# A change to a kernel

A Trainium2 kernel in Tile. Each change is traced through the code before it is run; then its result is given, and at the end why.

## The inputs

From the reference program:

~~~python
D_MODEL = 1024
BATCH = 1
SEQ = 256
DEPTH = 2
GRID_W = 64
CTX_LEN = 256
EPS = 1e-6
ROPE_BASE = 10000.0
ATTN_BLOCK = 128
A_HEADS = 4
A_DK = 128
A_DV = 128
A_WIDTH = A_HEADS * A_DK
HGRN_CHUNK = 16
B_HEADS = 4
B_HALF = 64
B_DV = 2 * B_HALF
B_WIDTH = B_HEADS * B_DV
EVEN_IN = 5 * A_WIDTH + 3 * B_WIDTH
C_HEADS = 16
C_KV_HEADS = 4
C_HEAD_DIM = 64
C_WINDOW = 128
ODD_IN = (C_HEADS + 2 * C_KV_HEADS) * C_HEAD_DIM
N_EXPERTS = 16
N_GROUPS = 4
EXPERTS_PER_GROUP = N_EXPERTS // N_GROUPS
TOP_K = 2
D_EXPERT = 1024
MOE_BLOCK = 128
N_EVEN = (DEPTH + 1) // 2
N_ODD = DEPTH // 2
F32 = jnp.float32
HEAD_DIM = 64
ATT_HEADS = D_MODEL // HEAD_DIM
ATT_WIDTH = ATT_HEADS * HEAD_DIM
ROT_DIM = HEAD_DIM // 4
ROPE_THETA = 500000.0
DILATED_PATTERNS = ((128, 1), (512, 4), (2048, 16))
MAX_REACH = 2048
Q_BLOCK = 128
SSM_WIDTH = D_MODEL // 2
SSM_GROUP = 16
SSM_GROUPS = SSM_WIDTH // SSM_GROUP
SSM_STATE = 64
POOL_WIDTH = 2 * D_MODEL
POOL_WINDOWS = (2, 4, 8, 16)
RMS_EPS = 1e-6
def setup_inputs(seed=0):
    out = dict(first_inputs(seed))
    for name, value in second_inputs(seed + 1).items():
        if name != "x":
            out[name + "_2"] = value
    return out
def setup_inputs(seed=0):
    import zlib
    import numpy as np
    out = dict(_drawn_inputs(seed))
    spreads = {}
    factors = {'hgrn_lb_logits': 8.0,
     'hgrn_onorm_g': 3.212,
     'swa_sink': 8.0,
     'ssm_a_re_2': 200.0,
     'ssm_glu_b_2': 8.0,
     'ssm_a_im_2': 33.768,
     'ssm_log_dt_2': 39.192,
     'ssm_b_re_2': 46.664,
     'ssm_b_im_2': 46.32,
     'ssm_c_re_2': 47.344,
     'ssm_c_im_2': 46.896}
    for name, (base, spread) in spreads.items():
        noise = np.random.default_rng([zlib.crc32(name.encode()), seed]).standard_normal(out[name].shape)
        drawn = base * np.exp(spread * noise) if base else spread * noise
        out[name] = __import__('jax').numpy.asarray(drawn.astype(out[name].dtype))
    for name, factor in factors.items():
        out[name] = (out[name] * factor).astype(out[name].dtype)
    return out
~~~

## The kernel

This version passes the check below. Parts that the changes do not touch are left out, as marked.

~~~python
import math
from contextlib import ExitStack
import numpy as np
import concourse.bass as bass
import concourse.tile as tile
from concourse import mybir
from concourse._compat import with_exitstack
from concourse.bass import ds
F32 = mybir.dt.float32
F32R = mybir.dt.float32r
BF16 = mybir.dt.bfloat16
I32 = mybir.dt.int32
# ... lines 13 to 16 left out
P = 128
D = 1024
NE = 16
# ... lines 20 to 36 left out
    same = (i[:, None] // CH) == (i[None, :] // CH)
# ... lines 38 to 76 left out
class Kern:
    NW = 14
    def __init__(self, ctx, tc, a, out, dbg=None):
# ... lines 80 to 82 left out
        self.R = ctx.enter_context(tc.tile_pool(name="R", bufs=1))
        self.W = ctx.enter_context(tc.tile_pool(name="W", bufs=self.NW))
        self.hl = ctx.enter_context(tc.tile_pool(name="hl", bufs=3))
# ... lines 86 to 95 left out
        at = 0
# ... lines 97 to 102 left out
        on = C.tile([P, P], BF16, name="ones_b")
# ... lines 104 to 141 left out
    def split(self, v, perm=False):
        nc = self.nc
        k, c = v.shape[1], v.shape[2]
        h = self.hl.tile([P, 1024], F32R, name="wh", tag="wh")[:, :k * c].rearrange("p (k c) -> p k c", k=k)
        l = self.hl.tile([P, 1024], F32R, name="wl", tag="wl")[:, :k * c].rearrange("p (k c) -> p k c", k=k)
# ... lines 147 to 158 left out
    def rows(self, W, K, c0, cn=512, perm=False):
# ... lines 160 to 175 left out
    def feat(self, outs, W, K, c0, x, xs, cn=512, perm=False, chk=False):
# ... lines 177 to 181 left out
    def tokm(self, outs, W, K, c0, x, ts, cn=512, chk=False):
# ... lines 183 to 187 left out
    def rsqrt(self, v, shape):
# ... lines 189 to 194 left out
        for _ in range(3):
# ... lines 196 to 263 left out
        W = self.a["ada_w"][layer]
# ... lines 265 to 302 left out
    def mod_row(self, layer, r, v, tag, bufs=2, pool=None):
# ... lines 304 to 329 left out
    def router_prep(self, layer, NT):
# ... lines 331 to 349 left out
        self.XG = [self.W.tile([P, 2, D], F32, name="xg", tag="w") for _ in range(nr)]
        self.rss = self.C.tile([P, NT, 2], F32, name="rss", tag="rss", bufs=1)
        self.NT = NT
# ... lines 353 to 372 left out
        nc, ps, wk, NT = self.nc, self.ps, self.wk, self.NT
# ... lines 374 to 391 left out
    def layer0(self):
        nc, tc, a = self.nc, self.tc, self.a
        with ExitStack() as st:
# ... lines 395 to 398 left out
            hu = [[self.unit("hT%s%d" % (s, i), F32R) for i in range(2)] for s in "hl"]
# ... lines 400 to 408 left out
            for _ in self.ada_group(0, 0):
# ... lines 410 to 431 left out
            def acc2(tag):
                return [ps.tile([P, 512], F32, name="mm", tag=tag, bufs=4 if tag == "up" else 2) for _ in range(2)]
# ... lines 434 to 446 left out
            Y = [self.R.tile([P, D], F32, name="Y", tag="big", bufs=5) for _ in range(4)]
# ... lines 448 to 638 left out
        on = wk.tile([P, P], F32, name="ong", bufs=1)
# ... lines 640 to 703 left out
    def route(self, NT, CB):
# ... lines 705 to 812 left out
        R=dict(idx=idx,wts=wts,cnt=cnt,mxi=mxi,ex=ex,pl=pl,inn=inn,tokf=tokf,wrow=wrow,oh=oh_)
# ... lines 814 to 824 left out
    def ffn(self, layer, NT, CB, rs, after, side=None):
        nc, tc, a = self.nc, self.tc, self.a
        wg, wu, wd = a["moe_w_gate"][layer], a["moe_w_up"][layer], a["moe_w_down"][layer]
        with ExitStack() as st:
# ... lines 829 to 833 left out
            self.ygb = 6 if big else 2
# ... lines 835 to 855 left out
            R = self.route(NT, CB)
# ... lines 857 to 869 left out
            def add_ps(t, c, o):
                f = wk.tile([P, 512], F32, name="fs", tag="yg", bufs=self.ygb)
# ... lines 872 to 874 left out
            over = lambda: self.overflow(NT, CB, wg, wu, wd, h2d, R, self.K, add1)
            if big:
                self.run_moe(NT, wg, wu, wd, h2d, yd, R, add, add_ps, over, after)
            else:
                self.run_small(NT, wg, wu, wd, R, add_ps, over, after, side)
    def gather(self, CB, h2d, idx, e, slot):
        nc, w, ps, ident = self.nc, self.wk, self.ps, self.ident
        if CB == 128:
            u = self.xu[slot % 2]
            xh, xl = u[:, 0], u[:, 1]
            xg = w.tile([P, D], F32, name="xg", tag="yg", bufs=self.ygb)
            nc.gpsimd.indirect_dma_start(out=xg[:], out_offset=None, in_=h2d[:, :], in_offset=bass.IndirectOffsetOnAxis(ap=idx[:, e:e + 1], axis=0))
            for q in range(2):
                tp = ps.tile([P, 4, P], F32, name="tp", tag="tp", bufs=self.tpb)
                for c in range(4):
                    nc.tensor.transpose(tp[:, c, :], xg[:, (q * 4 + c) * P:(q * 4 + c + 1) * P], ident)
                self.split_evac(xh[:, q * 4:q * 4 + 4, :], xl[:, q * 4:q * 4 + 4, :], tp)
            return (xh, xl)
        xT = w.tile([P, 8, CB], F32, name="xT", tag="xT", bufs=2)
        xg = w.tile([P, 512], F32, name="xg", tag="yg", bufs=self.ygb)
        nc.gpsimd.indirect_dma_start(out=xg[:], out_offset=None, in_=h2d.rearrange("t (h c) -> (t h) c", h=2), in_offset=bass.IndirectOffsetOnAxis(ap=idx[:, e:e + 1], axis=0))
        tp = ps.tile([P, 4, P], F32, name="tp", tag="tp", bufs=self.tpb)
        for c in range(4):
            nc.tensor.transpose(tp[:, c, :], xg[:, c * P:(c + 1) * P], ident)
        nc.vector.tensor_copy(xT.rearrange("p (h c) s -> p c h s", h=2), tp.rearrange("p c (h s) -> p c h s", h=2))
        return xT
    def mm(self, CB, out, x, load):
        nc = self.nc
        for k0 in range(0, 8, 2):
            v = load(k0)
            for k in range(k0, k0 + 2):
                if CB == 128:
                    h, l = self.split(v[:, k - k0:k - k0 + 1])
                    for f in range(2):
                        cs = slice(f * 512, (f + 1) * 512)
                        self.mm3(out[:, f], x[0][:, k], x[1][:, k], h[:, 0, cs], l[:, 0, cs], k == 0, k == 7)
                else:
                    for f in range(2):
                        nc.tensor.matmul(out[f * 64:f * 64 + 64, :], x[:, k, :], v[:, k - k0, f * 512:(f + 1) * 512], start=(k == 0), stop=(k == 7))
    def gu(self, CB, xT, lg, lu):
        nc, w, ps = self.nc, self.wk, self.ps
        shp = [P, 2, 512] if CB == 128 else [P, 512]
        nb = 1
        G = ps.tile(shp, F32, name="G", tag="G", bufs=nb)
        self.mm(CB, G, xT, lg)
        s = w.tile(shp, F32, name="s", tag="s", bufs=1 if CB == 128 else 2)
        U = ps.tile(shp, F32, name="U", tag="U", bufs=nb)
        if CB == 128:
            for h in range(2):
                self.last_a = nc.scalar.activation(s[:, h], G[:, h], AF.Silu).ins
            self.mm(CB, U, xT, lu)
            for h in range(2):
                self.last_v = nc.vector.tensor_tensor(s[:, h], s[:, h], U[:, h], op=OP.mult).ins
        else:
            nc.scalar.activation(s, G, AF.Silu)
            self.mm(CB, U, xT, lu)
            self.last_v = nc.vector.tensor_tensor(s, s, U, op=OP.mult).ins
        return s
    def down(self, CB, s, ld, store, slot):
        nc, w, ps, ident = self.nc, self.wk, self.ps, self.ident
        if CB == 128:
            u = self.hu[slot % 2]
            hT = (u[:, 0], u[:, 1])
            for q in range(2):
                tp = ps.tile([P, 4, P], F32, name="tp", tag="tp", bufs=self.tpb)
                for c in range(4):
                    nc.tensor.transpose(tp[:, c, :], s[:, q, c * P:(c + 1) * P], ident)
                self.split_evac(hT[0][:, q * 4:q * 4 + 4, :], hT[1][:, q * 4:q * 4 + 4, :], tp)
        else:
            hT = w.tile([P, 8, CB], F32, name="hTe", tag="hTe", bufs=2)
            tp = ps.tile([P, 4, P], F32, name="tp", tag="tp", bufs=self.tpb)
            for c in range(4):
                nc.tensor.transpose(tp[:, c, :], s[:, c * P:(c + 1) * P], ident)
            nc.vector.tensor_copy(hT.rearrange("p (h c) s -> p c h s", h=2), tp.rearrange("p c (h s) -> p c h s", h=2))
        shp = [P, 2, 512] if CB == 128 else [P, 512]
        Y = ps.tile(shp, F32, name="Y", tag="Y", bufs=1)
        self.mm(CB, Y, hT, ld)
        if store is None:
            return Y
        y = w.tile(shp, F32, name="y", tag="yg", bufs=self.ygb)
        if CB == 128:
            nc.vector.tensor_copy(y[:, 0], Y[:, 0])
            nc.scalar.copy(y[:, 1], Y[:, 1])
        else:
            nc.vector.tensor_copy(y, Y)
        store(y)
    def run_moe(self, NT, wg, wu, wd, h2d, yd, R, add, add_ps, over, after):
        nc, tc, w, ps, CB = self.nc, self.tc, self.wk, self.ps, P
        ld = lambda W: (lambda k: self.wload(W, k, 2, 0, D))
# ... lines 964 to 971 stand in the diff
            if e == NE - 1:
                with tc.issue_after(self.last_a):
                    for t, y in zip(order, got):
                        for r in range(2):
                            nc.scalar.mul(y[:, r], y[:, r], R["ws"][:, r, t:t + 1])
                        add(t, y)
            if e + 1 < NE:
# ... lines 979 to 987 stand in the diff
            nc.vector.tensor_scalar(ohT[:, t], self.K["iota"], f, None, op0=OP.is_equal)
        yh = [self.hl.tile([P, 1024], F32R, name="yh", tag="wh")[:, :512] for _ in range(2)]
        yl = [self.hl.tile([P, 1024], F32R, name="yl", tag="wl")[:, :512] for _ in range(2)]
# ... lines 991 to 996 stand in the diff
                nc.tensor.matmul(o[:, c], ohT[:, t], yh[c], start=True, stop=False)
                nc.tensor.matmul(o[:, c], ohT[:, t], yl[c], start=False, stop=True)
            for c in range(2):
                add_ps(t, c, o[:, c])
    def run_small(self, NT, wg, wu, wd, R, add_ps, over, after, side=None):
        nc, w, ps, CB = self.nc, self.wk, self.ps, 64
        ld = lambda W: (lambda k: self.wload(W, k, 2, 0, D))
        acc = [[ps.tile([P, 512], F32, name="acc", tag="acc", bufs=2 * NT) for _ in range(2)] for _ in range(NT)]
        tokt = w.tile([P, NT, NE], F32, name="tokt", tag="tokt", bufs=1)
        for t in range(NT):
            nc.vector.tensor_scalar(tokt[:, t], R["tokf"], -float(P * t), None, op0=OP.add)
        def rows(e):
            tp = ps.tile([P, 8, CB], F32, name="xp", tag="tp", bufs=self.tpb)
            for k in range(8):
                for i in range(3):
                    for t in range(NT):
                        nc.tensor.matmul(tp[:, k, :], self.hb[t][i][:, k * P:(k + 1) * P], R["oh"][:, t, e, :CB],
                                         start=(i == 0 and t == 0), stop=(i == 2 and t == NT - 1))
            xT = w.tile([P, 8, CB], F32, name="xT", tag="xT", bufs=2)
            self.last_v = nc.vector.tensor_copy(xT, tp).ins
            return xT
        def sums(e, Y):
            ohT = w.tile([P, NT, P], F32R, name="ohT", tag="ohT", bufs=2)
            for t in range(NT):
                nc.vector.tensor_scalar(ohT[:, t], self.K["iota"], tokt[:, t, e:e + 1], None, op0=OP.is_equal)
            yh = w.tile([P, 512], F32R, name="yh", tag="yh", bufs=2)
            yl = w.tile([P, 512], F32R, name="yl", tag="yl", bufs=2)
            wr = R["wrow"][:, e:e + 1]
            nc.scalar.mul(yh, Y, wr)
            nc.vector.scalar_tensor_tensor(yl, Y, wr, yh.bitcast(F32), op0=OP.mult, op1=OP.subtract)
            def f():
                for y in (yh, yl):
                    for t in range(NT):
                        for c in range(2):
                            r = slice(64 * c, 64 * c + 64)
                            nc.tensor.matmul(acc[t][c], ohT[r, t], y[r], start=(e == 0 and y is yh), stop=(e == NE - 1 and y is yl))
            return f
# ... lines 1034 to 1041 stand in the diff
                while self.side_step(side):
                    pass
            s = self.gu(CB, xT, ld(wg[e]), ld(wu[e]))
            if pend:
                pend()
            for _ in range(2):
                if side and 0 < e < NE - 1:
                    self.side_step(side)
# ... lines 1050 to 1055 stand in the diff
            for c in range(2):
                add_ps(t, c, acc[t][c])
    def side_step(self, side):
        with self.tc.issue_after(self.last_v):
            return next(side, True) is None
    def overflow(self, NT, CB, wg, wu, wd, h2d, R, consts, add):
        nc,w,tc=self.nc,self.wk,self.tc
        CO=NT*P-CB; nb=CO//CB
        mreg=nc.values_load(R['mxi'][:1,0:1],min_val=0,max_val=NT*P)
        with tc.If(mreg>CB):
            tabo=tc.dram_tile([NE*CO,1],I32,name="tabo%d"%CB); ydo=tc.dram_tile([NE*CO,D],F32,name="ydo%d"%CB)
            z=w.tile([P,D],F32,name="zo",tag="yg",bufs=self.ygb)
            nc.vector.memset(z,0.0)
            for i in range(NE*CO//P): nc.sync.dma_start(ydo[i*P:(i+1)*P,:],z)
            zi=w.tile([P,NE*CO//P],I32,name="zi",tag="zi",bufs=1)
            nc.vector.memset(zi,0)
            nc.sync.dma_start(tabo.rearrange("(p c) one -> p (c one)",p=P),zi)
            tok=w.tile([P,4],I32,name="tok",tag="tok",bufs=1)
            nc.gpsimd.iota(tok,pattern=[[P,4]],base=0,channel_multiplier=1)
            o=w.tile([P,2,NT],F32,name="dof",tag="dof",bufs=1)
            nc.vector.scalar_tensor_tensor(o,R['ex'],float(CO),R['pl'],op0=OP.mult,op1=OP.add)
            nc.vector.scalar_tensor_tensor(o,R['inn'],float(BIG),o,op0=OP.mult,op1=OP.add)
            do=w.tile([P,2,NT],I32,name="do",tag="do",bufs=1)
            nc.vector.tensor_scalar(do,o,-float(CB),None,op0=OP.add)
            for r in range(2):
                for t in range(NT):
                    nc.gpsimd.indirect_dma_start(out=tabo[:,:],out_offset=bass.IndirectOffsetOnAxis(ap=do[:,r,t:t+1],axis=0),
                        in_=tok[:,t:t+1],in_offset=None,bounds_check=NE*CO-1,oob_is_err=False)
            self.ou=[self.unit("ou%d"%i) for i in range(4)]
            with tc.For_i(0,NE) as e:
                creg=nc.values_load(R['cnt'][:1,ds(e,1)],min_val=0,max_val=NT*P)
                with tc.For_i(0,nb) as b:
                    with tc.If(creg>(b+1)*CB):
                        self.block(CB,CO,e,b,wg,wu,wd,h2d,ydo,tabo,consts)
            for t in range(NT):
                f=None
                for r in range(2):
                    y=w.tile([P,D],F32,name="yg",tag="yg",bufs=self.ygb)
                    nc.vector.memset(y,0.0)
                    nc.gpsimd.indirect_dma_start(out=y[:],out_offset=None,in_=ydo[:,:],in_offset=bass.IndirectOffsetOnAxis(ap=do[:,r,t:t+1],axis=0),bounds_check=NE*CO-1,oob_is_err=False)
                    if r==0:
                        f=y
                        nc.vector.tensor_scalar(f,y,R['wts'][:,r,t:t+1],None,op0=OP.mult)
                    else:
                        nc.vector.scalar_tensor_tensor(f,y,R['wts'][:,r,t:t+1],f,op0=OP.mult,op1=OP.add)
                add(t,f)
    def block(self, CB, CO, e, b, wg, wu, wd, h2d, yd, tab, consts):
        nc, w = self.nc, self.wk
        ix = w.tile([P, 1], I32, name="ixo", tag="ixo", bufs=1)
        r0 = e * CO + b * CB
        if CB == 128:
            nc.gpsimd.dma_start(ix, tab[ds(r0, CB), :])
        else:
            nc.gpsimd.dma_start(ix[:64], tab[ds(r0, 64), :])
            nc.gpsimd.dma_start(ix[64:], tab[ds(r0, 64), :])
            nc.vector.tensor_scalar(ix, ix, 2.0, self.K['half'], op0=OP.mult, op1=OP.add)
        def ld(W):
            V = W.rearrange("e (k p) c -> e p k c", p=P)
            def f(k):
                v = self.ou[k // 2].rearrange("p (k c) -> p k c", k=2)
                nc.sync.dma_start(v, V[ds(e, 1), :, k:k + 2, :].rearrange("e p k c -> p (e k) c"))
                return v
            return f
        xT = self.gather(CB, h2d, ix, 0, 0)
        s = self.gu(CB, xT, ld(wg), ld(wu))
        def st(y):
            if CB == 128:
                nc.gpsimd.dma_start(yd[ds(r0, CB), :], y.rearrange("p h c -> p (h c)"))
            else:
                for h in range(2):
                    nc.gpsimd.dma_start(yd[ds(r0, 64), h * 512:(h + 1) * 512], y[h * 64:h * 64 + 64, :])
        self.down(CB, s, ld(wd), st, 0)
    def fetch(self, t, R, yd):
        u = self.W.tile([P, 2, D], F32, name="yg", tag="w")
        for r in range(2):
            self.nc.gpsimd.indirect_dma_start(out=u[:, r], out_offset=None, in_=yd[:, :],
                                              in_offset=bass.IndirectOffsetOnAxis(ap=R["dest"][:, r, t:t + 1], axis=0))
        return u
    def units1(self):
        v4 = lambda t: t.rearrange("p (k c) -> p k c", k=8)
# ... lines 1136 to 1139 left out
    def layer1(self):
        nc, tc, a = self.nc, self.tc, self.a
        with ExitStack() as st:
# ... lines 1143 to 1160 left out
            up = [ps.tile([P, 512], F32, name="mm", tag="up", bufs=4) for _ in range(4)]
# ... lines 1162 to 1177 left out
            def queries(s):
                b = [ps.tile([P, 2, 256], F32, name="qb", tag="mm", bufs=2) for _ in range(2)]
# ... lines 1180 to 1187 left out
            def attend(s, t):
                pT = [self.W.tile([P, 4, 4, P], F32, name="pT", tag="w") for _ in range(2)]
# ... lines 1190 to 1236 left out
            for c in range(2):
                cs = slice(c * 512, (c + 1) * 512)
                o = [ps.tile([P, 512], F32, name="mm", tag="up", bufs=4) for _ in range(2)]
# ... lines 1240 to 1294 left out
    def sincos_small(self, b, n):
        nc, wk = self.nc, self.wk
        tt = self.hl.tile([P, 1024], F32, name="sct", tag="wh")
# ... lines 1298 to 1324 left out
    def ssm_prep(self):
# ... lines 1326 to 1334 left out
        hl = lambda nm, tag: self.hl.tile([P, 1024], F32, name=nm, tag=tag)
        t0 = hl("pr0", "wh")
# ... lines 1337 to 1346 left out
        are, aim, ldt = (wk.tile([P, 16], F32, name="sp%d" % c, bufs=1) for c in range(3))
# ... lines 1348 to 1352 left out
        V.tensor_tensor(ar, are, dt, op=OP.mult)
# ... lines 1354 to 1366 left out
        V.tensor_tensor(den, are, are, op=OP.mult)
# ... lines 1368 to 1371 left out
        V.tensor_tensor(cr, nr, are, op=OP.mult)
# ... lines 1373 to 1375 left out
        V.tensor_tensor(ci, ni, are, op=OP.mult)
# ... lines 1377 to 1380 left out
        tb = hl("pr1", "wl")
        tx = hl("pr2", "wl")
# ... lines 1383 to 1404 left out
        for c, nm in enumerate(("ssm_c_re_2", "ssm_c_im_2")):
            tc_ = hl("pr3", "wl")
# ... lines 1407 to 1425 left out
        for k in range(8):
            n = 2 ** k
            for q in range(4):
# ... lines 1429 to 1433 left out
                et = hl("pr4", "wl").rearrange("p (c j t) -> p c j t", c=2, j=4)
# ... lines 1435 to 1473 left out
    def proj2(self, x, W, K, c0, tag, bufs):
        b = [self.ps.tile([P, 2, 256], F32, name="pj", tag=tag, bufs=bufs) for _ in range(2)]
# ... lines 1476 to 1484 left out
    def even2(self):
        nc, tc, a = self.nc, self.tc, self.a
        with ExitStack() as st:
# ... lines 1488 to 1510 left out
            for s in range(2):
# ... lines 1512 to 1517 left out
                o = [ps.tile([P, 512], F32, name="pv", tag="pj", bufs=4) for _ in range(2)]
# ... lines 1519 to 1526 left out
            o = [ps.tile([P, 512], F32, name="yo", tag="pj", bufs=4) for _ in range(4)]
# ... lines 1528 to 1629 left out
    def odd2(self):
        nc, tc, a = self.nc, self.tc, self.a
        with ExitStack() as st:
# ... lines 1633 to 1667 left out
            def outputs(g, mh, gt):
# ... lines 1669 to 1674 left out
                if g == 0:
                    o = [ps.tile([P, 512], F32, name="yo", tag="yo", bufs=4) for _ in range(4)]
# ... lines 1677 to 1716 left out
~~~

## The check

Each version is built for the chip and then run in the instruction-level simulator with its race detector on. The run must end, and the outputs must be finite and agree with the reference within bounds. A version can fail by a data race, a semaphore race, a deadlock, NaN or inf, wrong values, a read of memory that it has not written, or a refusal by the build. The simulator fills memory that was never written with NaN and refuses most reads of bytes that still belong to an earlier tile. Tile gives a tile its slot at its first write; tiles of one tag take their slots in the order in which the code first writes them, while other ready work may be reordered; a deadlock over slots is found when the kernel is built. The race detector takes semaphore waits and drains, with what follows from them, as order. Queue order serves between TensorE's matmuls and transposes, except in the row-tile case below; on another engine it does not order a compute instruction's write after an earlier compute instruction's read, whatever the distance. It also counts as data races, when nothing orders them, two engines on one PSUM bank and 32-partition quadrant, reads included; two matmuls from different row tiles of one tiling mode into one bank and quadrant; and two Pool instructions in which different Q7 cores both read or both write the same 16 partitions, the cores being counted from each operand's start partition. A wait on an engine's compute instruction covers its earlier compute instructions. Most reads of SBUF or PSUM bytes last written under another tensor's name are refused, padding included.

## Change 1, to the kernel above

~~~diff
--- before.py
+++ after.py
@@ -964,8 +964,6 @@
         order = list(range(2, NT)) + [0, 1]
         xT = self.gather(CB, h2d, R["idx"], 0, 0)
         for e in range(NE):
-            if e == NE // 2:
-                over()
             if e == NE - 1:
                 got = [self.fetch(t, R, yd) for t in order]
             s = self.gu(CB, xT, ld(wg[e]), ld(wu[e]))
@@ -979,9 +977,8 @@
                 xT = self.gather(CB, h2d, R["idx"], e + 1, e + 1)
                 self.down(CB, s, ld(wd[e]), lambda y: nc.gpsimd.dma_start(yd[e * CB:e * CB + CB, :], y.rearrange("p h c -> p (h c)")), e)
         Y = self.down(CB, s, ld(wd[e]), None, e)
-        after()
         last = slice(NE - 1, NE)
-        ohT = w.tile([P, NT, P], F32R, name="ohT", tag="s", bufs=1)
+        ohT = w.tile([P, 2 * NT, P], F32R, name="ohT", tag="yg", bufs=self.ygb)
         for t in range(NT):
             f = w.tile([P, 1], F32, name="tokt", tag="tokt", bufs=2)
             nc.vector.tensor_scalar(f, R["tokf"][:, last], -float(P * t), None, op0=OP.add)
@@ -991,6 +988,8 @@
         for c in range(2):
             nc.scalar.mul(yh[c], Y[:, c], R["wrow"][:, last])
             nc.vector.scalar_tensor_tensor(yl[c], Y[:, c], R["wrow"][:, last], yh[c].bitcast(F32), op0=OP.mult, op1=OP.subtract)
+        over()
+        after()
         for i, t in enumerate(order):
             o = ps.tile([P, 2, 512], F32, name="yo", tag="GUYG"[i], bufs=1)
             for c in range(2):
@@ -1034,8 +1033,6 @@
         xT = rows(0)
         pend = None
         for e in range(NE):
-            if e == NE // 2:
-                over()
             if e == NE - 2:
                 self.gains2()
             if side and e == NE - 1:
@@ -1050,6 +1047,7 @@
             if e + 1 < NE:
                 xT = rows(e + 1)
             pend = sums(e, self.down(CB, s, ld(wd[e]), None, e))
+        over()
         after()
         pend()
         for t in range(NT):
~~~

### Trace

1. Hunks in order.
 - `run_moe`: `over()` leaves the top of trip e=8.
 - `run_moe`: `after()` leaves its place behind the last `down`. `ohT` goes from tag "s" (bufs=1) to tag "yg" (bufs=`self.ygb`), with shape [P, 2*NT, P].
 - `run_moe`: `over()` and `after()` now stand after `yh`/`yl` are written and before the `yo` matmuls.
 - `run_small`: `over()` leaves trip e=8 and stands after trip 15, between `pend = sums(...)` and `after()`.

2. Shape and space of `ohT`. `"GUYG"[i]` with `order = list(range(2, NT)) + [0, 1]` fits NT=4. The tile is 2·4·128·4 = 4096 bytes per partition, and the largest other "yg" tiles, [P, D] F32, are also 4096, so the slot size stays. Only `ohT[:, t]` for t=0..3 is written, and only `ohT[:, t]` is read by the matmuls, so the unwritten half is never touched. The `is_equal` write into F32R keeps its engine and form.

3. Does `ohT` block anything inside `over()`? It now lives across the overflow. Overflow calls `gu`, which takes tag "s" with bufs=1. On the old tag that would wait on a reader placed later; the new tag avoids it. In "yg", `ygb = 6 if big`, so five slots remain. Overflow uses `z`, then per block `xg` and later `y`, then `f` plus one `y`: two at most in printed code. Afterwards `add_ps` takes `fs` tiles one at a time while `ohT` is held. This fits.

4. Do `yh`/`yl` starve `split`? Pool `hl` has bufs=3. First writes go yh[0], yl[0], yh[1], yl[1], so two "wh" and two "wl" slots are held until the `yo` matmuls, after `over()`. In a block, `mm` runs k=0..7. Trip k=0 takes one `wh` and one `wl`, and `mm3` reads them for f=0 and f=1. Trip k=1 asks for the next pair, whose only free slot was k=0's, and k=0's readers are all earlier in code. k=7 is alike. Slots come from a free set by release, not by a fixed rotation that would return to yh[0]. One slot each suffices, with less overlap and no cycle.

5. PSUM in `run_moe`. The last `Y` (tag "Y", bufs=1) is read by `nc.scalar.mul(yh[c], Y[:, c], ...)` and the `scalar_tensor_tensor`, both before `over()`. Overflow's G, U and Y tiles therefore find released slots. The `yo` tiles on G, U, Y, G come after the overflow's readers. Each `o[:, c]` starts with `start=True` in its own bank, so bits left by overflow matmuls are cleared, as the Trainium skill's PSUM page describes.

6. Units. `self.ou` asks for four units. At the old place `xT` for e=8 was pending in `self.xu`, with later experts still to run. At the new place the `got` tiles have been consumed by `add(t, y)` and no weights of this loop remain to be loaded. `self.unit` is in left-out lines, so its pool is not judged.

7. `over()` in `run_small`. Held at the call: `ohT`, `yh`, `yl` of e=15, each from its own tag with bufs=2, and the `acc` banks. Overflow with CB=64 uses, among others, tags "xT", "hTe", "s", "yg", "tp", G, U, Y; none is held, since `sums` has already read Y. At the old place an `xT` was held, so pressure on its tag is lower now. "yg" has two slots: `f` and the second `y` make two. The `acc` group stays open over the If, but overflow's `start` flags act on other banks, so the sum is kept and `pend()` adds its last part.

8. Do moved reads meet overwritten data? `R['mxi']`, `cnt`, `ex`, `pl`, `inn`, `wts` are read later than before. The printed tags first used between the old and new places are "tokt" in `run_moe`, plus whatever `gains2` and the side generator use. Some of their tags and their W slots lie in left-out lines, as does the body of `after()`, which in `run_moe` now runs with two `wh`/`wl` slots held. These decide only if they keep units, or need two such slots at once.

9. Values and `last_v`/`last_a`. In `run_moe` overflow now adds its share after `add(t, y)`, so the sum has the same terms in another fp32 order. `gu` inside overflow leaves `self.last_v` pointing into the If. The printed `side_step` calls all precede the new `over()`, and no printed use follows before the next `gu` or `rows`.

10. Weighing: no printed line yields a fault. The riskiest access is the `yo` matmuls' read of `yh`, `yl` and `ohT` across the overflow. It is closed by `bufs=3` in `hl` and by the six "yg" slots. The remaining risk is a slot deadlock in the hidden `after()` or side code. The forecast is a pass.

Verdict before the run: it passes the check (chance of passing: 77 in 100).

### Result

The version deadlocked.

~~~text
DeadlockException: Deadlock detected!
Tile zo_9345 (needed by I-9342, BassTileConditionalBlock from kernel.py::1063) is waiting for a slot of tag 'yg' of pool 'wkM0' (bufs=6); only 1 of that tag's slots is held (by ohT_9307), but this control-flow block can't start until as many are free as its body uses.
If the tiles on a line above must be live at the same time, raise bufs= for their tag or give some of them another tag.
  line 1711, in kernel: with tile.TileContext(nc) as tc:
~~~

## Trying a fix

The message says that the overflow's `tc.If` in `wkM0` waits for "yg" slots while `ohT` holds one of six: this block starts only when all the "yg" slots its body uses are free. With NT=4 the body's code writes eleven "yg" tiles (`zo`, `xg`, `y`, eight in the final loop), so it uses all six. `ohT` is read by the `yo` matmuls behind `over()`, which closes a cycle. The moved `over()` and the new tag set it off; steps 3 and 4 count only simultaneous tiles. `yh` and `yl` hold two of three "wh" and "wl" slots, which 24 `split` calls also want. A repair that only moves the call needs a late place with none held: behind `gu`, "s" is held, behind `down`, `Y`. The top of the last trip holds neither.

~~~diff
--- before.py
+++ after.py
@@ -966,4 +966,5 @@
         for e in range(NE):
             if e == NE - 1:
+                over()
                 got = [self.fetch(t, R, yd) for t in order]
             s = self.gu(CB, xT, ld(wg[e]), ld(wu[e]))
@@ -989,5 +990,4 @@
             nc.scalar.mul(yh[c], Y[:, c], R["wrow"][:, last])
             nc.vector.scalar_tensor_tensor(yl[c], Y[:, c], R["wrow"][:, last], yh[c].bitcast(F32), op0=OP.mult, op1=OP.subtract)
-        over()
         after()
         for i, t in enumerate(order):
~~~

At the top of trip 15 no printed "yg", "s", "wh", "wl", G, U or Y tile waits for a later reader, and `xT` is in `self.xu[1]`, whereas `block` writes `self.xu[0]`. The `got` units come after the overflow. In `run_small`, `ohT`, `yh` and `yl` have tags the body does not use. Left open: `after()` with two "wh" and "wl" slots held, and units kept by side work when `run_small` needs four. A pass is likelier than not. Chance of passing: 70 in 100.

The patched version passed the check.

The run confirms that the block is admitted at the top of trip 15 and that the late `over()` in `run_small` and `after()` with `yh` and `yl` held pass; nothing ran on a chip. The patch cures the fault: no printed tile with a reader behind the block holds a "yg" slot. `self.unit` is left out, so that the four units of `self.ou` find slots beside `xT` rests on the run alone. It gives up the place behind the last `down` in `run_moe`. Whether "wh" and "wl" alone would have blocked is not proven.

## Why change 1 failed

The rule comes from the message: a `tc.If` body is admitted as one unit, against the free slots of each tag it uses, so where the body's tiles of a tag are all first written inside it, as here, a tile of that tag that is written before it and last read after it, by work that cannot be reordered ahead of it, closes a cycle when it leaves fewer slots free than the body uses. In the passing kernel `over()` stood at trip 8, before `ohT`, `yh` and `yl` were first written, so none of them could hold a slot against the block.

On a chip. The build stops while the instructions are being ordered, so no program exists and nothing reaches a chip.

The trace in hindsight. Step 3 went wrong: "two at most in printed code. Afterwards `add_ps` takes `fs` tiles one at a time while `ohT` is held. This fits." It measured the peak of live tiles, as if the body could recycle the five free slots one by one. How a `tc.If` block is admitted was assumed, not checked. The same step's "the new tag avoids it" holds for tag "s" alone: the wait on a reader placed after the block moved to tag "yg".

Step 4 used the same measure with "One slot each suffices". The message does not name "wh" or "wl", and the patched version moves the block ahead of `ohT`, `yh` and `yl` together, so a fault there is likely and not shown. Step 10 relied on both steps and placed the remaining risk in hidden code; its "no printed line yields a fault" is false, since the deciding lines are printed.

Step 7's verdict rests on its "none is held", not on its count of two: the printed lines of `run_small` hold no "yg" tile at the call.

To carry over. When a `tc.If` body stands between the first write and the last read of a tile that the body does not itself use, check whether the body uses that tile's pool tag, and, where the body's tiles of that tag are all first written inside it, compare the slots the body uses in all (never more than `bufs`) with those free at its start, not the peak of tiles live at once.
